# A change to a kernel

A Trainium2 kernel in Tile. Each change is traced through the code before it is run; then its result is given, and at the end why.

## The inputs

From the reference program:

~~~python
D_MODEL = 1024
BATCH = 1
SEQ = 512
DEPTH = 1
ATTN_HEADS = 8
ATTN_KV_HEADS = 2
ATTN_HEAD_DIM = 128
IDX_HEADS = 4
IDX_HEAD_DIM = 64
TOPK_MAX = 256
Q_BLOCK = 128
ROPE_THETA = 500000.0
ROPE_FRACTION = 4
SSD_EXPAND = 2
SSD_D_INNER = SSD_EXPAND * D_MODEL
SSD_HEAD_DIM = 64
SSD_HEADS = SSD_D_INNER // SSD_HEAD_DIM
SSD_GROUPS = 4
SSD_STATE = 128
SSD_CONV = 4
SSD_CHUNK = 128
SSD_CONV_CH = SSD_D_INNER + 2 * SSD_GROUPS * SSD_STATE
MEM_LEN = 256
MEM_HEADS = 4
MEM_HEAD_DIM = D_MODEL // MEM_HEADS
PEER_HEADS = 8
PEER_N_KEYS = 128
PEER_N_EXPERTS = PEER_N_KEYS * PEER_N_KEYS
PEER_KEY_DIM = 128
PEER_TOPK = 16
PEER_TOKEN_BLOCK = 128
N_BRANCHES = 2
EPS = 1e-6
IN_SPLIT_SIZES = (
    ATTN_HEADS * ATTN_HEAD_DIM,
    ATTN_KV_HEADS * ATTN_HEAD_DIM,
    ATTN_KV_HEADS * ATTN_HEAD_DIM,
    IDX_HEADS * IDX_HEAD_DIM,
    IDX_HEAD_DIM,
    IDX_HEADS,
    SSD_D_INNER,
    SSD_CONV_CH,
    SSD_HEADS,
    N_BRANCHES * D_MODEL,
)
DEPTH_2 = 2
DIFF_HEADS = 4
def setup_inputs(seed=0):
    out = dict(first_inputs(seed))
    for name, value in second_inputs(seed + 1).items():
        if name != "x":
            out[name + "_2"] = value
    for name, value in third_inputs(seed + 2).items():
        if name != "x":
            out[name + "_3"] = value
    return out
def setup_inputs(seed=0):
    import zlib
    import numpy as np
    out = dict(_drawn_inputs(seed))
    spreads = {}
    factors = {}
    for name, (base, spread) in spreads.items():
        noise = np.random.default_rng([zlib.crc32(name.encode()), seed]).standard_normal(out[name].shape)
        drawn = base * np.exp(spread * noise) if base else spread * noise
        out[name] = __import__('jax').numpy.asarray(drawn.astype(out[name].dtype))
    for name, factor in factors.items():
        out[name] = (out[name] * factor).astype(out[name].dtype)
    return out
~~~

## The kernel

This version passes the check below. Parts that the changes do not touch are left out, as marked.

~~~python
import math
from contextlib import ExitStack, contextmanager
import numpy as np
import concourse.bass as bass
import concourse.tile as tile
from concourse import mybir
F32 = mybir.dt.float32
F32R = mybir.dt.float32r
BF16 = mybir.dt.bfloat16
I32 = mybir.dt.int32
U32 = mybir.dt.uint32
AF = mybir.ActivationFunctionType
ALU = mybir.AluOpType
AX = mybir.AxisListType
PSUM = bass.MemoryType.PSUM
DRAM = bass.MemoryType.DRAM
NEG = -1.0e30
T = 512
NT = 4
D = 1024
def make_consts():
# ... lines 22 to 27 left out
    out["c_sq"] = np.stack([ident, triu, negm], axis=1).reshape(128, 384)
# ... lines 29 to 56 left out
    out["c_d12"] = np.concatenate([d1, d2], axis=1).astype(f)
    out["c_iota"] = np.broadcast_to(np.arange(128, dtype=f)[None], (128, 128)).astype(f)
# ... lines 59 to 67 left out
def pack(I):
# ... lines 69 to 73 left out
    for n in ("norm_mix_g", "norm_cross_g", "norm_mem_g", "norm_ffn_g", "dt_bias", "a_log", "d_skip", "ssd_norm_g"):
# ... lines 75 to 78 left out
    g["w_idx"] = tpack(np.concatenate([w[:, 1536:1860], w[:, 6980:7012]], axis=1), 356)
# ... lines 80 to 83 left out
    for q in range(4):
        cols += list(range(q * 512, q * 512 + 512)) + list(range(2048 + q * 128, 2048 + q * 128 + 128))
        cols += list(range(2560 + q * 128, 2560 + q * 128 + 128))
    cols = np.array(cols)
    g["w_xbc"] = fpack(xbc[:, cols])
    cw = np.concatenate([a["conv_w"][0][:, 0, :], a["conv_b"]], axis=0)[:, cols]
# ... lines 90 to 92 left out
    ws = a["w_ssd_branch"][0].reshape(4, 512, 1024)
    g["w_ssd_branch"] = np.stack([
        fpack(ws[q]).reshape(4, 2, 128, 4, 128).transpose(0, 2, 1, 3, 4) for q in range(4)])
    g["w_out"] = tpack(a["w_out"][0], 512)
    g["w_cross_q"] = fpack(a["w_cross_q"][0])
    g["w_cross_k"] = fpack(a["w_cross_kv"][0][:, :1024])
    g["w_cross_v"] = tpack(a["w_cross_kv"][0][:, 1024:], 512)
    g["w_cross_out"] = tpack(a["w_cross_out"][0], 512)
# ... lines 101 to 106 stand in the diff
    g["w_even_f"] = fpack(np.concatenate([w[:, :1024], w[:, 1536:]], axis=1))
    g["w_even_v"] = tpack(w[:, 1024:1536], 512)
    g["diff_lambda"] = a["diff_lambda_2"][0].reshape(1, 256)
    g["diff_subln_g"] = a["diff_subln_g_2"]
    g["conv_w_2"] = a["conv_w_2"][0].reshape(3, 4, 128).transpose(2, 1, 0)
    g["w_out_even"] = tpack(a["w_out_even_2"][0], 512)
    g["w_odd"] = tpack(a["w_in_odd_2"][0], 512)
# ... lines 114 to 130 left out
    g["mla_norm"] = np.concatenate([a["mla_q_norm_3"], a["mla_kv_norm_3"]], axis=1)
# ... lines 132 to 140 left out
    for n in ("mla", "dil", "mem"):
        g[f"w_br_{n}"] = fpack(a[f"w_br_{n}_3"][0]).reshape(4, 2, 128, 4, 128).transpose(0, 2, 1, 3, 4)
    g["w_o"] = tpack(a["w_o_3"][0], 512)
    g["ln3"] = np.concatenate([a[f"ln{i}_{s}_3"] for i in (1, 2, 3) for s in ("g", "b")], axis=0)
    g.update(make_consts())
    return {k: np.ascontiguousarray(v) for k, v in g.items()}
class Build:
# ... lines 148 to 154 stand in the diff
        self.wsp = p("wsplit", 5)
# ... lines 156 to 161 stand in the diff
        self.ident, self.triu, self.negm = sq[:, 0], sq[:, 1], sq[:, 2]
        self.mhalf = self.const.tile([128, 16], F32, name="mhalf")
        nc.vector.memset(self.mhalf, -0.5)
    @contextmanager
    def pools(self, **kw):
        with ExitStack() as st:
            ps = {}
            for name, spec in kw.items():
                bufs, side = spec if isinstance(spec, tuple) else (spec, None)
                k = {"side": side} if side else {}
# ... lines 172 to 180 stand in the diff
        return (pool.tile(shape, F32R, name=tag + "h", tag=tag + "h"),
                pool.tile(shape, F32R, name=tag + "l", tag=tag + "l"))
    def split(self, h, l, src):
        self.nc.scalar.activation(h, src, AF.Copy)
        self.nc.vector.tensor_sub(l, src, h.bitcast(F32))
    def wload(self, src, k, n):
        raw = self.raw.tile([128, 1024], F32, name="wr", tag="wr")
        rv = raw[:, :k * n].rearrange("p (k n) -> p k n", k=k)
        self.nc.sync.dma_start(rv, src)
        h, l = self.pair(self.wsp, [128, 1024], "w")
        self.split(h[:, :k * n], l[:, :k * n], raw[:, :k * n])
        return (h[:, :k * n].rearrange("p (k n) -> p k n", k=k),
                l[:, :k * n].rearrange("p (k n) -> p k n", k=k))
    def mm3(self, ps, a, b, start, stop):
        mm = self.nc.tensor.matmul
        mm(ps, a[0], b[0], start=start, stop=False)
        mm(ps, a[0], b[1], start=False, stop=False)
# ... lines 198 to 209 stand in the diff
        for i in blocks:
            ws = [self.wload(wd[i, j], 2, nw) for j in range(kt // 2)]
            for t in tts:
                ps = self.psum()
                for k in range(kt):
                    w = ws[k // 2]
                    c = slice(t * 128, t * 128 + 128)
                    self.mm3(ps[:, :nw], (x[0][:, xk + k, c], x[1][:, xk + k, c]),
                             (w[0][:, k % 2], w[1][:, k % 2]), k == 0, k == kt - 1)
                evac(i, t, ps[:, :nw])
                yield
    def lin_f(self, *a, **k):
        for _ in self.g_lin_f(*a, **k):
            pass
    def lin_t(self, *a, **k):
        for _ in self.g_lin_t(*a, **k):
            pass
    def weave(self, main, fill, per):
        due = 0.0
        for _ in main:
            due += per
            while due >= 1.0:
                due -= 1.0
                next(fill, None)
        for _ in fill:
            pass
    def bcast(self, pool, src, n, tag, eng=None):
        t = pool.tile([128, n], F32, name=tag, tag=tag)
        (eng or self.nc.sync).dma_start(t, src[0].partition_broadcast(128))
        return t
    def xa(self):
        return self.pair(self.xap, [128, 8, 512], "xa")
    def dtile(self, shape, dt=F32):
        self.n_dram += 1
        return self.dram.tile(shape, dt, name=f"scratch{self.n_dram}")
    def transposes(self, srcs, rows=128):
        ps = self.psum("pt")
        for i, s in enumerate(srcs):
            self.nc.tensor.transpose(ps[:rows, i * 128:(i + 1) * 128], s, self.ident)
        return ps[:rows, :len(srcs) * 128]
    def rstd(self, ss, n, eps, w=1):
        r = self.sm(w, f"rstd{w}")
        self.nc.gpsimd.tensor_scalar(r, ss, 1.0 / n, eps, op0=ALU.mult, op1=ALU.add)
        self.nc.gpsimd.tensor_tensor(r, r, self.mhalf[:, :w], op=ALU.pow)
        return r
    def sumsq(self, pool, src, n, out=None):
        j = pool.tile([128, n], BF16, name="junk", tag="junk")
        ss = self.sm(1, "ss") if out is None else out
        self.nc.scalar.activation(j, src, AF.Square, accum_out=ss)
        return ss
    def to_f(self, src, dst, t, nk=8, k0=0):
        for h in range(0, nk, 4):
            m = min(4, nk - h)
            ps = self.transposes([src[:, (h + i) * 128:(h + i + 1) * 128] for i in range(m)])
# ... lines 264 to 273 stand in the diff
        r = self.rstd(self.sumsq(pool, f, D), D, eps)
        y = pool.tile([128, D], F32, name="xn", tag="xn")
        self.nc.vector.scalar_tensor_tensor(y, f, r, g, op0=ALU.mult, op1=ALU.mult)
        self.nc.vector.tensor_add(x[:, t], x[:, t], y)
    def layer_norm(self, src, dst, g, b, eps=1e-5):
        nc = self.nc
# ... lines 280 to 284 left out
        r = self.rstd(mv[:, 1:2], 1, eps)
        nc.vector.scalar_tensor_tensor(dst, src, mv[:, 0:1], g, op0=ALU.subtract, op1=ALU.mult)
        nc.vector.scalar_tensor_tensor(dst, dst, r, b, op0=ALU.mult, op1=ALU.add)
    def softmax(self, p, lg, scale, normalize=True):
        nc = self.nc
        m, s, r = self.sm(1, "smm"), self.sm(1, "sms"), self.sm(1, "smr")
        nc.vector.tensor_reduce(m, lg, axis=AX.X, op=ALU.max)
        nc.vector.tensor_scalar(m, m, -scale, None, op0=ALU.mult)
        nc.scalar.activation(p, lg, AF.Exp, bias=m, scale=scale, accum_out=s)
        nc.vector.reciprocal(r, s)
        if normalize:
            nc.vector.tensor_scalar(p, p, r, None, op0=ALU.mult)
        return s, r
    def rope(self, pool, v, nh, half, cos, sin, tag):
# ... lines 299 to 302 left out
        for d, (u, w) in zip(ts, ((x1, c), (x2, s), (x2, c), (x1, s))):
            nc.vector.tensor_tensor(d, u, w, op=ALU.mult)
        nc.vector.tensor_sub(x1, ts[0], ts[1])
        nc.vector.tensor_add(x2, ts[2], ts[3])
    def ffn(self, x, name, evac):
        nc, A = self.nc, self.A
        g, u, d = A["ffn_g" + name], A["ffn_u" + name], A["ffn_d" + name]
        with self.pools(ffp=2, fft=3) as (fp, ft):
            for lo in range(0, 22, 4):
                n = min(4, 22 - lo)
                f = self.pair(fp, [128, 4, 512], "f")
                for i in range(n):
                    sg = ft.tile([128, 512], F32, name="sg")
                    pr = ft.tile([128, 512], F32, name="pr")
                    self.lin_f(x, 8, g, [lo + i], lambda _, ps: nc.scalar.activation(sg, ps, AF.Silu))
                    self.lin_f(x, 8, u, [lo + i], lambda _, ps: nc.vector.tensor_mul(pr, sg, ps))
                    self.split(f[0][:, i], f[1][:, i], pr)
                for h in range(2):
                    ws = [self.wload(d[h, lo // 2 + j], 2, 512) for j in range(n // 2)]
                    for t in range(NT):
                        ps = self.psum()
                        c = slice(t * 128, t * 128 + 128)
                        for k in range(n):
                            w = ws[k // 2]
                            self.mm3(ps, (f[0][:, k, c], f[1][:, k, c]), (w[0][:, k % 2], w[1][:, k % 2]),
                                     k == 0, k == n - 1)
                        evac(t, h, lo == 0, ps)
    def t5_tiles(self, pool):
        nc, A = self.nc, self.A
        out = []
        with self.pools(t5=2) as tp:
# ... lines 334 to 339 left out
            for h in range(4):
                ps = self.psum()
# ... lines 342 to 344 left out
                d = self.dtile([128 * 384])
# ... lines 346 to 348 left out
                out.append(b)
# ... lines 350 to 352 left out
    def diff_mix(self, x, mix, bias, c31):
        nc, A = self.nc, self.A
        with self.pools(da=1, dw=1, dq=2, ds=6, dt=3) as (da, dw, dq, ds, dtp):
            dl = self.bcast(dw, A["diff_lambda"], 256, "dl")
# ... lines 357 to 360 left out
            nc.vector.tensor_reduce(lam2, pr, axis=AX.X, op=ALU.add)
# ... lines 362 to 365 left out
            nc.vector.tensor_scalar(nlam, nlam, -linit, None, op0=ALU.add)
            gs = self.bcast(da, A["diff_subln_g"], 128, "subln")
            nc.vector.tensor_scalar(gs, gs, 1.0 - linit, None, op0=ALU.mult)
# ... lines 369 to 373 left out
            def heads(h):
                q, k = self.pair(dq, [128, 512], "dq"), self.pair(dq, [128, 512], "dk")
                qk[h] = q, k
                yield from self.g_lin_f(x, 8, w, [h], lambda _, ps: self.split(q[0], q[1], ps))
                yield from self.g_lin_f(x, 8, w, [4 + h], lambda _, ps: self.split(k[0], k[1], ps))
            def gated_conv(i):
                z = dw.tile([128, 512], F32, name="gcz")
                y = dw.tile([128, 512], F32, name="gcy")
                yield from self.g_lin_f(x, 8, w, [12 + i], lambda _, ps: nc.scalar.activation(z, ps, AF.Copy))
                yield from self.g_lin_f(x, 8, w, [16 + i], lambda _, ps: nc.vector.tensor_mul(z, z, ps))
                nc.vector.tensor_scalar(y, z, cw[:, i, 2:3], None, op0=ALU.mult)
                for s in (1, 2):
                    nc.vector.scalar_tensor_tensor(y[:, s:], z[:, :512 - s], cw[:, i, 2 - s:3 - s], y[:, s:],
                                                   op0=ALU.mult, op1=ALU.add)
                yield from self.g_lin_f(x, 8, w, [8 + i], lambda _, ps: nc.vector.tensor_mul(y, y, ps))
                self.split(mix[0][:, 4 + i], mix[1][:, 4 + i], y)
            def attention(h):
                q, k = qk.pop(h)
                a = dq.tile([128, 4, 128], F32, name="ao")
                for qb in range(NT):
                    n = (qb + 1) * 128
                    c = slice(qb * 128, n)
                    ps = []
                    for m in range(2):
                        r = slice(64 * m, 64 * m + 64)
                        l = self.psum("pa")
                        w1 = max(n, 256)
                        self.mm3(l[:, :w1], (q[0][r, c], q[1][r, c]), (k[0][r, :w1], k[1][r, :w1]), True, True)
                        lg = ds.tile([128, 512], F32, name="lg")
                        w0 = max(0, n - 256)
                        if w0:
                            nc.vector.tensor_scalar(lg[:, :w0], l[:, :w0], 0.125, c31[:, h:h + 1], op0=ALU.mult, op1=ALU.add)
                        nc.vector.scalar_tensor_tensor(lg[:, w0:n], l[:, w0:n], 0.125, bias[h][:, 256 - (n - w0):],
                                                       op0=ALU.mult, op1=ALU.add)
                        ps.append((lg, self.softmax(lg[:, :n], lg[:, :n], 1.0, normalize=False)))
                    (p0, (s0, r0)), (p1, (_, r1)) = ps
                    nc.vector.scalar_tensor_tensor(r1, s0, nlam, r1, op0=ALU.mult, op1=ALU.mult)
                    nc.vector.scalar_tensor_tensor(p0[:, :n], p1[:, :n], r1, p0[:, :n], op0=ALU.mult, op1=ALU.add)
                    pt = dtp.tile([128, 512], F32, name="dpt")
                    nc.scalar.activation(pt[:, :n], self.transposes([p0[:, s * 128:s * 128 + 128] for s in range(qb + 1)]), AF.Copy)
                    o = self.psum("po")
                    for s in range(qb + 1):
                        sc, hc = slice(s * 128, s * 128 + 128), slice(h * 128, h * 128 + 128)
                        self.mm1(o[:, :128], pt[:, sc], v[:, s, hc], s == 0, s == qb)
                    nc.scalar.activation(a[:, qb], o[:, :128], AF.Copy, scale=r0)
                    yield
# ... lines 420 to 422 left out
                nc.vector.tensor_reduce(ss, sq, axis=AX.X, op=ALU.add)
# ... lines 424 to 426 left out
                self.split(mix[0][:, h], mix[1][:, h], self.transposes([a[:, t] for t in range(NT)]))
            self.lin_t(x, 8, A["w_even_v"], [0], 512, lambda _, t, ps: nc.scalar.activation(v[:, t], ps, AF.Copy))
            for _ in heads(0):
                pass
            def fill():
                for h in range(4):
                    if h < 3:
                        yield from heads(h + 1)
                    yield from gated_conv(h)
            def main():
                for h in range(4):
                    yield from attention(h)
            self.weave(main(), fill(), 1.34)
    def second_block(self, x):
        nc, A = self.nc, self.A
# ... lines 442 to 445 left out
        for layer in range(2):
# ... lines 447 to 450 left out
            xa = self.xa()
# ... lines 452 to 457 left out
            with self.pools(mixp=1) as mp:
# ... lines 459 to 465 left out
                with self.pools(nrm=2, ng=1) as (nrm, ng):
                    g = self.bcast(ng, g2[4 * layer + 1:4 * layer + 2], D, "g")
                    f = ng.tile([128, 4, D], F32, name="f")
                    def evac(i, t, ps):
# ... lines 470 to 474 left out
            xa = self.xa()
            with self.pools(accp=1) as ap:
# ... lines 477 to 479 left out
                acc = ap.tile([128, 4, D], F32, name="acc")
                def evac(t, h, first, ps):
# ... lines 482 to 491 left out
    def sgu_mix(self, x):
        nc, A = self.nc, self.A
        with self.pools(sg=1, sw=2) as (sg, sw):
# ... lines 495 to 506 left out
            def ev(i, t, ps):
                nc.scalar.activation(v[:, t, (i - 2) * 512:(i - 1) * 512], ps, AF.Gelu)
                if i == 3:
                    self.layer_norm(v[:, t], v[:, t], lg, lb)
                    self.split(vp[0][:, t], vp[1][:, t], v[:, t])
# ... lines 512 to 516 left out
            for g in range(8):
                c = slice(g * 128, g * 128 + 128)
                ps = self.psum()
                pv = ps.rearrange("p (n c) -> p n c", n=4)
# ... lines 521 to 542 left out
    def g_gates(self, x, pool, wd, tiles, gd):
        def ev(i, ps):
            o = pool.tile([128, 512], F32, name="fo")
            self.nc.scalar.activation(o, ps, AF.Sigmoid)
            self.nc.sync.dma_start(gd[i], o)
        yield from self.g_lin_f(x, 8, wd, tiles, ev)
    def dilated(self, x, out, gates):
        nc, A = self.nc, self.A
        sc = 128.0 ** -0.5
        with self.pools(dc=1, dq=2, dl=3) as (dc, dq, dl):
# ... lines 553 to 568 left out
            def attention(h):
                q0, k0, q12, k12, v = qkv.pop(h)
                slope = 2.0 ** (-8.0 * (h + 1) / 12.0)
                for r in range(NT):
# ... lines 573 to 581 left out
                    pt = dl.tile([128, 768], F32, name="pt3")
# ... lines 583 to 594 left out
    def mla(self, x, out, fill):
        nc, A = self.nc, self.A
        with self.pools(ma=1, mb=2) as (ma, mb), ExitStack() as st:
# ... lines 598 to 603 left out
            with self.pools(mc=1, md=2) as (mc, md):
                g = self.bcast(mc, A["mla_norm"], 512, "mlag")
                ct = mc.tile([128, 4, 544], F32, name="ct")
                def ev(i, t, ps):
                    nc.scalar.activation(ct[:, t, i * 272:(i + 1) * 272], ps, AF.Copy)
                    if i == 0:
                        return
                    y = md.tile([128, 512], F32, name="cn")
                    for b in range(2):
                        c = slice(256 * b, 256 * b + 256)
                        r = self.rstd(self.sumsq(md, ct[:, t, c], 256), 256, 1e-5)
                        nc.vector.scalar_tensor_tensor(y[:, c], ct[:, t, c], r, g[:, c], op0=ALU.mult, op1=ALU.mult)
                    self.to_f(y, cf, t, nk=4)
                    nc.vector.tensor_copy(kr[:, t], ct[:, t, 512:544])
                    self.rope(mb, kr[:, t:t + 1], 1, 16, cs[:, 0, t], cs[:, 1, t], "rk")
# ... lines 619 to 621 left out
            def main():
                for hb in range(2):
# ... lines 624 to 629 left out
                    def evk(i, t, ps):
                        pv = ps.rearrange("p (h e) -> p h e", h=4)
# ... lines 632 to 636 left out
                    for h in range(4):
# ... lines 638 to 642 left out
                        qt, kt = qk
                        for t in range(NT):
# ... lines 645 to 648 left out
                            _, r = self.softmax(p, ps, sc, normalize=False)
                            pt = mp.tile([128, 512], F32, name="mpt")
# ... lines 651 to 660 left out
    def mem_side(self, pool, src, wk, nk, wv, nv, g=None):
        nc = self.nc
        kt = self.pair(pool, [128, nk, 256], "memk")
        v = self.pair(pool, [128, 2, 512 * nv], "memv")
        with self.pools(msa=1, msb=2) as (ma, mb):
# ... lines 666 to 679 left out
    def mem_attention(self, q, kt, v, out, heads, tiles, scale):
        nc = self.nc
        with self.pools(pta=2, ptb=6) as (pa, pb):
            for h in range(heads):
                pt = self.pair(pa, [128, 2, 512], "mempt")
# ... lines 685 to 702 left out
    def third_block(self, x):
        nc, A = self.nc, self.A
        alpha = 2.0 ** 0.25
        def half_ffn(name):
            xa = self.xa()
# ... lines 708 to 710 left out
            def evac(t, h, first, ps):
# ... lines 712 to 721 left out
        xa = self.xa()
# ... lines 723 to 727 left out
        gd, md = self.dtile([24, 128, T]), self.dtile([2, 8, 128, T])
        wg = A["w_gates3"]
        with self.pools(fl3=4) as fl, ExitStack() as rst:
            def keep(b):
# ... lines 732 to 737 left out
            with self.pools(bro=1) as bo:
# ... lines 739 to 741 left out
                with self.pools(mm=1) as mp:
                    kt, v = self.mem_side(mp, A["mem_3"], A["w_mem_k"], 4, A["w_mem_v"], 1)
# ... lines 744 to 756 left out
            with norm(1) as ln:
                def evac(i, t, ps):
# ... lines 759 to 769 left out
        nc, A = self.nc, self.A
# ... lines 771 to 801 left out
    def dsa(self, x, ad):
        nc, A = self.nc, self.A
        sc = 128.0 ** -0.5
        with self.pools(sa=1, sb=2, sd=4) as (sa, sb, sd):
# ... lines 806 to 811 left out
            def ev(i, t, ps):
                if i < 2:
                    nc.scalar.activation(qk[:, t, i * 512:(i + 1) * 512], ps, AF.Copy)
                    self.rope(sa, qk[:, t, i * 512:(i + 1) * 512].rearrange("p (h e) -> p h e", e=128), 4, 16,
                              cos[:, t, :16], sin[:, t, :16], "rq")
                    return
                nc.scalar.activation(qk[:, t, 1024:], ps[:, :256], AF.Copy)
                nc.scalar.activation(v[:, t], ps[:, 256:], AF.Copy)
                self.rope(sa, qk[:, t, 1024:].rearrange("p (h e) -> p h e", e=128), 2, 16,
                          cos[:, t, :16], sin[:, t, :16], "rk")
# ... lines 822 to 865 left out
            kt = self.pair(sa, [128, 2, 512], "kt")
# ... lines 867 to 869 left out
            for qb in range(NT):
                n = (qb + 1) * 128
                for g in range(2):
# ... lines 873 to 878 left out
                    for j in range(4):
# ... lines 880 to 885 left out
                        pt = sd.tile([128, 512], F32, name="spt")
# ... lines 887 to 894 left out
    def mix_inputs(self, x, pool, xbcd, zd):
        nc, A = self.nc, self.A
        cv = pool.tile([128, 24, 5], F32, name="convw", bufs=1)
        nc.sync.dma_start(cv, A["conv"])
        def store(f, d):
            def ev(*a):
                o = pool.tile([128, 512], F32, name="fo")
                nc.scalar.activation(o, a[-1], f)
                nc.sync.dma_start(d(*a[:-1]), o)
# ... lines 904 to 930 left out
    def ssd(self, acc, xbcd, zd, scale):
        nc, A = self.nc, self.A
        with self.pools(ea=1, eb=2) as (ea, eb):
# ... lines 934 to 950 left out
            at = ea.tile([32, 512], F32, name="acst")
            nc.vector.tensor_copy(at, self.transposes([acs[:, c] for c in range(4)], 32))
            ad = self.dtile([32, 512])
            nc.sync.dma_start(ad, at)
# ... lines 955 to 957 left out
            def prepare(g, c):
                h8, cc = slice(g * 8, g * 8 + 8), slice(c * 128, c * 128 + 128)
# ... lines 960 to 972 left out
                ps = self.psum("pa")
# ... lines 974 to 986 left out
                if c < 3:
# ... lines 988 to 994 left out
                    ps = self.psum("pa")
# ... lines 996 to 1004 left out
            for n, (g, c) in enumerate(steps):
                if n < 15:
                    prepare(*steps[n + 1])
                cf, z, xt, dec, xd, y, sc, cd = ready.pop((g, c))
                h8, cc = slice(g * 8, g * 8 + 8), slice(c * 128, c * 128 + 128)
                if c == 0:
                    ng = self.bcast(ea, A["ssd_norm_g"][:, g * 512:(g + 1) * 512], 512, "ssdg")
                    yp = self.pair(ea, [128, 4, 512], "yp")
                yd = self.psum("po")
# ... lines 1014 to 1016 left out
                if c:
                    yo = self.psum("pa")
# ... lines 1019 to 1030 left out
                nc.gpsimd.tensor_mul(yv, yv, ng)
                self.to_f(yv, yp, c, nk=4)
                yield
                if c < 3:
                    continue
                for i in range(0, 8, 2):
                    w = self.wload(A["w_ssd_branch"][g, i // 2].rearrange("p a k n -> p (a k) n"), 8, 128)
                    for j in range(2):
                        ps = self.psum()
                        for k in range(4):
                            self.mm3(ps, (w[0][:, 4 * j + k], w[1][:, 4 * j + k]), (yp[0][:, k], yp[1][:, k]), k == 0, k == 3)
                        if g == 0:
                            nc.vector.tensor_copy(acc[:, i + j], ps)
                        else:
                            nc.vector.tensor_add(acc[:, i + j], acc[:, i + j], ps)
            s4 = self.sm(4, "ss4")
            nc.vector.tensor_reduce(s4, ssq, axis=AX.X, op=ALU.add)
            nc.vector.tensor_copy(scale, self.rstd(s4, 2048, 1e-6, 4))
    def first_mix(self):
        nc, A = self.nc, self.A
        xa = self.xa()
        with self.pools(nrm=2, ng=1) as (nrm, ng):
            g = self.bcast(ng, A["norm_mix_g"], D, "g")
            xi = ng.tile([128, 4, D], F32, name="xi")
            for t in range(NT):
                nc.sync.dma_start(xi[:, t], A["x"][t * 128:t * 128 + 128])
            self.rms_f(nrm, xi, g, xa)
        xbcd, zd, gd = self.dtile([24, 128, T]), self.dtile([4, 4, 128, 512]), self.dtile([16, 128, T])
        ad = self.dtile([8, 128, T])
        with ExitStack() as lst:
            dp, fl = lst.enter_context(self.pools(dtp=1, fl=4))
            self.dtr = dp.tile([128, 4, 32], F32, name="dtr")
            rs = dp.tile([128, 4], F32, name="rs")
            self.weave(self.dsa(xa, ad), self.mix_inputs(xa, fl, xbcd, zd), 40 / 46)
            acc = lst.enter_context(self.pools(acc1=1)).tile([128, 8, 512], F32, name="acc1")
            self.weave(self.ssd(acc, xbcd, zd, rs), self.g_gates(xa, fl, A["w_gates"], range(16), gd), 1.0)
            rd = self.dtile([T])
            nc.sync.dma_start(rd.rearrange("(c p) -> p c", p=128), rs)
            rb, mpool = lst.enter_context(self.pools(g2=1, mp1=1))
            rb = rb.tile([128, T], F32, name="rb")
            nc.sync.dma_start(rb, rd.partition_broadcast(128))
            at = self.xa()
            for k in range(8):
                r = fl.tile([128, 512], F32, name="fo")
                nc.sync.dma_start(r, ad[k])
                self.split(at[0][:, k], at[1][:, k], r)
            mp = self.pair(mpool, [128, 8, 512], "mp1")
            def ev(i, ps):
                s, u = (fl.tile([128, 512], F32, name="fo") for _ in range(2))
                nc.sync.dma_start(s, gd[8 + i])
                nc.sync.dma_start(u, gd[i])
                nc.gpsimd.tensor_mul(s, s, rb)
                nc.gpsimd.tensor_mul(s, s, acc[:, i])
                nc.vector.tensor_mul(u, u, ps)
                nc.vector.tensor_add(s, s, u)
                self.split(mp[0][:, i], mp[1][:, i], s)
            self.lin_f(at, 8, A["w_attn_branch"], range(8), ev)
            x = self.ctx.enter_context(self.pools(xp=(1, "right"))).tile([128, 4, D], F32, name="x")
            for t in range(NT):
# ... lines 1090 to 1092 left out
    def open_x(self):
        return self.ctx.enter_context(self.pools(xp=1)).tile([128, 4, D], F32, name="x")
    def residual(self, x):
        def evac(i, t, ps):
            o = x[:, t, i * 512:(i + 1) * 512]
            self.nc.vector.tensor_add(o, o, ps)
        return evac
    def cross(self, x):
        nc, A = self.nc, self.A
        with self.pools(cr=1) as cr:
            kt, v = self.mem_side(cr, A["mem"], A["w_cross_k"], 8, A["w_cross_v"], 2, A["norm_mem_g"])
            xa = self.xa()
            with self.pools(nrm=2, ng=1) as (nrm, ng):
                g = self.bcast(ng, A["norm_cross_g"], D, "g")
                self.rms_f(nrm, x, g, xa)
            q = self.pair(cr, [128, 8, 512], "cq")
            self.lin_f(xa, 8, A["w_cross_q"], range(8), lambda i, ps: self.split(q[0][:, i], q[1][:, i], ps))
            out = self.xa()
            for _ in self.mem_attention(q, kt, v, out, 4, 2, 256.0 ** -0.5):
                pass
# ... lines 1113 to 1168 stand in the diff
            keys = pool.tile([128, 8, 128], F32, name="keys")
            nc.sync.dma_start(keys, A["keys"][half])
            for j in range(8):
                i = 8 * half + j
                q = pool.tile([128, T], F32, name="pq")
                self.lin_f(x, 8, A["w_peer_q"], [i], lambda _, ps: nc.scalar.activation(q, ps, AF.Copy))
                ps = self.psum("pa")
                for t in range(NT):
                    c = slice(t * 128, t * 128 + 128)
                    self.mm1(ps[:, c], q[:, c], keys[:, j])
                s = pool.tile([128, NT, 128], F32, name="psc")
                nc.scalar.activation(s, ps.rearrange("p (t k) -> p t k", t=NT), AF.Copy)
                for t in range(NT):
                    self.top16(s[:, t], vals[:, t, i], idx[:, t, i])
    def top16(self, s, vals, idx):
        nc = self.nc
        nc.vector.max(vals[:, :8], s)
        nc.vector.max_index(idx[:, :8], vals[:, :8], s)
# ... lines 1187 to 1193 stand in the diff
            for t in range(NT):
                sc = pa.tile([128, 8, 16], F32, name="sc")
                ci = pa.tile([128, 8, 16], U32, name="ci")
                for h in range(8):
                    cand = pb.tile([128, 16, 16], F32, name="cand")
                    nc.vector.tensor_tensor(cand, vals[:, t, 2 * h, :, None].to_broadcast([128, 16, 16]),
                                            vals[:, t, 2 * h + 1, None, :].to_broadcast([128, 16, 16]), op=ALU.add)
                    self.top16(cand.rearrange("p a b -> p (a b)"), sc[:, h], ci[:, h])
                    yield
                g = pa.tile([128, 8, 16], F32, name="g")
# ... lines 1204 to 1206 left out
                nc.vector.tensor_reduce(s8, g, axis=AX.X, op=ALU.add)
                nc.vector.reciprocal(s8, s8)
                nc.vector.tensor_mul(g, g, s8[:, :, None].to_broadcast([128, 8, 16]))
                es = []
                ib = pa.tile([128, 16, 16], BF16, name="ib")
                nc.vector.tensor_copy(ib, idx[:, t])
                ibv = ib.rearrange("p (h two) i -> p h two i", two=2)
                for k in range(2):
                    pi = pa.tile([128, 8, 16], U32, name="pi")
                    nc.vector.tensor_scalar(pi, ci, *((4, None) if k == 0 else (15, None)),
                                            op0=ALU.logical_shift_right if k == 0 else ALU.bitwise_and)
                    pf = pa.tile([128, 8, 16], BF16, name="pf")
                    nc.vector.tensor_copy(pf, pi)
                    yield
                    e = pa.tile([128, 128], F32, name=f"e{k}")
                    for q in range(2):
                        hs = slice(4 * q, 4 * q + 4)
                        oh = pa.tile([128, 4, 16, 16], BF16, name="oh")
                        nc.vector.tensor_tensor(oh.rearrange("p h a b -> p (h a) b"),
                                                pf[:, hs].rearrange("p h a -> p (h a)")[:, :, None].to_broadcast([128, 64, 16]),
                                                io16[:, None, :].to_broadcast([128, 64, 16]), op=ALU.is_equal)
                        yield
                        for h in range(4):
                            nc.vector.tensor_tensor(oh[:, h], oh[:, h], ibv[:, 4 * q + h, k, None, :].to_broadcast([128, 16, 16]), op=ALU.mult)
# ... lines 1231 to 1238 stand in the diff
                for i in range(3):
                    nc.vector.tensor_copy(gwp[i][:, c], rem)
# ... lines 1241 to 1247 stand in the diff
                        oa = pb.tile([128, 4, 128], BF16, name="oa")
                        ob = pb.tile([128, 4, 128], BF16, name="ob")
                        for o, k in ((oa, 0), (ob, 1)):
                            nc.vector.tensor_tensor(o, iob[:, None, :].to_broadcast([128, 4, 128]),
                                                    eab[:, k, tok, None].to_broadcast([128, 4, 128]), op=ALU.is_equal)
                        ps = self.psum("pa")
                        obs = []
                        for i in range(3):
                            og = pb.tile([128, 4, 128], BF16, name=f"og{i}")
                            nc.gpsimd.tensor_tensor(og, ob, gwp[i][:, tok, None].to_broadcast([128, 4, 128]), op=ALU.mult)
                            obs.append(og)
# ... lines 1259 to 1262 left out
                        yield
                    nc.sync.dma_start(gd[u], gs)
    def first_block(self):
        nc, A = self.nc, self.A
# ... lines 1267 to 1269 left out
        with self.pools(nrm=2, ng=1) as (nrm, ng):
            g = self.bcast(ng, A["norm_final_g"], D, "g")
            for t in range(NT):
                r = self.rstd(self.sumsq(nrm, x[:, t], D), D, 1e-6)
                nc.vector.scalar_tensor_tensor(x[:, t], x[:, t], r, g, op0=ALU.mult, op1=ALU.mult)
        return x
def body(tc, A, out, stages=(1, 2, 3)):
    with ExitStack() as ctx:
        b = Build(tc, A, out, ctx)
        if 1 in stages:
            x = b.first_block()
        else:
            x = b.open_x()
            for t in range(NT):
# ... lines 1284 to 1288 left out
        else:
            v = out.rearrange("(c p) d -> p c d", p=128) if stages == (1,) else out.rearrange("(p c) d -> p c d", c=4)
            for t in range(NT):
                tc.nc.sync.dma_start(v[:, t], x[:, t])
def kernel(**inputs):
# ... lines 1294 to 1298 left out
    aps = {n: nc.dram_tensor(n, a.shape, mybir.dt.from_np(a.dtype), kind="ExternalInput").ap() for n, a in arrays.items()}
    out = nc.dram_tensor("out", (T, D), F32, kind="ExternalOutput").ap()
# ... lines 1301 to 1303 left out
    return r.results[0]["out"].reshape(1, T, D)
~~~

## The check

Each version is built for the chip and then run in the instruction-level simulator with its race detector on. The run must end, and the outputs must be finite and agree with the reference within bounds. A version can fail by a data race, a semaphore race, a deadlock, NaN or inf, wrong values, a read of memory that it has not written, or a refusal by the build. The simulator fills memory that was never written with NaN and refuses most reads of bytes that still belong to an earlier tile. Tile gives a tile its slot at its first write; tiles of one tag take their slots in the order in which the code first writes them, while other ready work may be reordered; a deadlock over slots is found when the kernel is built.

## Change 1, to the kernel above

~~~diff
--- before.py
+++ after.py
@@ -101,6 +101,7 @@
     g["w_peer_q"] = fpack(a["w_peer_q"][0])
     g["keys"] = a["peer_sub_keys"][0].reshape(2, 8, 128, 128).transpose(0, 3, 1, 2)
     g["peer_u"] = a["peer_u"][0].reshape(128, 128, 8, 128).transpose(0, 3, 2, 1)
+    g["peer_ur"] = a["peer_u"][0]
     g["peer_v"] = a["peer_v"][0].reshape(128, 128, 1024)
     g["rel_bias"] = a["rel_bias_2"]
     w = a["w_in_even_2"][0]
@@ -148,7 +149,6 @@
     def __init__(self, tc, A, out, ctx):
         self.tc, self.nc, self.A, self.out, self.ctx = tc, tc.nc, A, out, ctx
         p = lambda name, bufs, **k: ctx.enter_context(tc.tile_pool(name=name, bufs=bufs, **k))
-        self.ps_pool = p("ps", 8, space=PSUM)
         self.dram = p("dram", 1, space=DRAM)
         self.const = p("const", 1)
         self.raw = p("wraw", 3)
@@ -156,6 +156,8 @@
         self.small = p("small", 8)
         self.xap = p("xap", 1)
         self.n_dram = 0
+        self.ps_open = ctx.enter_context(ExitStack())
+        self.banks(pl=3, pa=2, po=1, pt=2)
         nc = self.nc
         sq = self.const.tile([128, 3, 128], F32, name="c_sq")
         nc.sync.dma_start(sq, A["c_sq"].rearrange("p (a b) -> p a b", a=3))
@@ -172,9 +174,13 @@
                 ps[name] = st.enter_context(
                     self.tc.tile_pool(name=name, bufs=bufs, reuse_waits="tile", **k))
             yield [ps[n] for n in kw] if len(ps) > 1 else ps[next(iter(kw))]
-    BANKS = {"pl": 3, "pa": 2, "po": 1, "pt": 2}
+    def banks(self, **kinds):
+        self.ps_open.close()
+        self.kinds = kinds
+        self.ps_pool = self.ps_open.enter_context(
+            self.tc.tile_pool(name="ps", bufs=8, space=PSUM, reuse_waits="tile"))
     def psum(self, kind="pl"):
-        return self.ps_pool.tile([128, 512], F32, name=kind, tag=kind, bufs=self.BANKS[kind])
+        return self.ps_pool.tile([128, 512], F32, name=kind, tag=kind, bufs=self.kinds[kind])
     def sm(self, n, tag, dt=F32):
         return self.small.tile([128, n], dt, name=tag, tag=tag)
     def pair(self, pool, shape, tag):
@@ -198,12 +204,13 @@
         mm(ps, a[1], b[0], start=False, stop=stop)
     def mm1(self, ps, a, b, start=True, stop=True):
         self.nc.tensor.matmul(ps, a, b, start=start, stop=stop)
-    def g_lin_f(self, x, kt, wd, tiles, evac, n=512):
+    def g_lin_f(self, x, kt, wd, tiles, evac, n=512, c0=0):
+        c = slice(c0, c0 + n)
         for i in tiles:
             w = self.wload(wd[i], kt, 128)
             ps = self.psum()
             for k in range(kt):
-                self.mm3(ps[:, :n], (w[0][:, k], w[1][:, k]), (x[0][:, k, :n], x[1][:, k, :n]), k == 0, k == kt - 1)
+                self.mm3(ps[:, :n], (w[0][:, k], w[1][:, k]), (x[0][:, k, c], x[1][:, k, c]), k == 0, k == kt - 1)
             evac(i, ps[:, :n])
             yield
     def g_lin_t(self, x, kt, wd, blocks, nw, evac, tts=range(NT), xk=0):
@@ -264,10 +271,10 @@
             pv = ps.rearrange("p (k t) -> p k t", k=m)
             c = slice(t * 128, t * 128 + 128)
             self.split(dst[0][:, k0 + h:k0 + h + m, c], dst[1][:, k0 + h:k0 + h + m, c], pv)
-    def rms_f(self, pool, x, g, dst, eps=1e-6, tiles=range(NT)):
+    def rms_f(self, pool, x, g, dst, eps=1e-6, tiles=range(NT), keep={}):
         for t in tiles:
             r = self.rstd(self.sumsq(pool, x[:, t], D), D, eps)
-            y = pool.tile([128, D], F32, name="xn", tag="xn")
+            y = keep[t] if t in keep else pool.tile([128, D], F32, name="xn", tag="xn")
             self.nc.vector.scalar_tensor_tensor(y, x[:, t], r, g, op0=ALU.mult, op1=ALU.mult)
             self.to_f(y, dst, t)
     def post_rms(self, pool, f, g, x, t, eps=1e-6):
@@ -1113,56 +1120,114 @@
             self.lin_t(out, 8, A["w_cross_out"], [0, 1], 512, self.residual(x))
     def peer(self, x):
         nc, A = self.nc, self.A
-        xa = self.xa()
-        with self.pools(nrm=2, ng=1) as (nrm, ng):
-            g = self.bcast(ng, A["norm_ffn_g"], D, "g")
-            self.rms_f(nrm, x, g, xa)
-        act = self.dtile([128, 128, T])
-        gd = self.dtile([16, 128, 128, 32])
-        with self.pools(pk=1) as pk:
-            eab = pk.tile([128, 2, T], BF16, name="eab")
-            gw = pk.tile([128, T], F32, name="gwt")
-            gwp = [pk.tile([128, T], BF16, name=f"gwp{i}") for i in range(3)]
-            iob = pk.tile([128, 128], BF16, name="iob")
-            vals = pk.tile([128, NT, 16, 16], F32, name="vals")
-            idx = pk.tile([128, NT, 16, 16], U32, name="idx")
-            with self.pools(uo=3, tk=2) as (uo, tk):
-                iof = tk.tile([128, 128], F32, name="iof")
-                nc.sync.dma_start(iof, A["c_iota"])
-                nc.vector.tensor_copy(iob, iof)
-                self.peer_scores(xa, vals, idx, tk)
-                fill = self.peer_select(vals, idx, eab, gw, gwp, iob, gd)
-                for e in range(128):
-                    def ev(_, ps):
-                        o = uo.tile([128, T], F32, name="uo")
-                        nc.scalar.activation(o, ps, AF.Gelu)
-                        nc.sync.dma_start(act[e], o)
-                    self.lin_f(xa, 8, A["peer_u"], [e], ev)
-                    for _ in range(2):
-                        next(fill, None)
-                for _ in fill:
+        n = T - 128
+        split = 76
+        act = self.dtile([split, 128, n])
+        gd = self.dtile([12, 128, 128, 32])
+        with self.pools(ps=1, gt=4, gj=2) as (sp, gp, gj):
+            xa = self.xa()
+            xr = sp.tile([128, D], F32, name="xr")
+            with self.pools(nrm=2, ng=1) as (nrm, ng):
+                g = self.bcast(ng, A["norm_ffn_g"], D, "g")
+                self.rms_f(nrm, x, g, xa, keep={0: xr})
+            sel = {k: sp.tile([128, 128], d, name=f"sel_{k}") for k, d in (("g", F32), ("e", I32), ("d", F32))}
+            def row(table, k):
+                r = gp.tile([128, D], F32, name="row")
+                nc.gpsimd.indirect_dma_start(
+                    out=r, out_offset=None, in_=table,
+                    in_offset=bass.IndirectOffsetOnAxis(ap=sel["e"][:, k:k + 1], axis=0))
+                return r
+            def gathered(ahead=3):
+                w = sel["d"]
+                for table in (A["peer_ur"], A["peer_v"].rearrange("a b d -> (a b) d")):
+                    rows = [row(table, k) for k in range(ahead)]
+                    for k in range(128):
+                        if k + ahead < 128:
+                            rows.append(row(table, k + ahead))
+                        r = rows.pop(0)
+                        if table is A["peer_ur"]:
+                            j = gj.tile([128, D], BF16, name="gjunk")
+                            nc.vector.scalar_tensor_tensor(j, r, 1.0, xr, op0=ALU.mult, op1=ALU.mult,
+                                                           accum_out=w[:, k:k + 1])
+                        else:
+                            nc.vector.scalar_tensor_tensor(x[:, 0], r, w[:, k:k + 1], x[:, 0], op0=ALU.mult, op1=ALU.add)
+                        yield
+                    if table is A["peer_ur"]:
+                        nc.scalar.activation(w, w, AF.Gelu)
+                        nc.vector.tensor_mul(w, w, sel["g"])
+            sparse = gathered()
+            due = [0.0]
+            def step(gen, rate):
+                due[0] += rate
+                while due[0] >= 1.0:
+                    due[0] -= 1.0
+                    next(gen, None)
+            with self.pools(pk=1) as pk:
+                eab = pk.tile([128, 2, n], BF16, name="eab")
+                gw = pk.tile([128, n], F32, name="gwt")
+                gwp = [pk.tile([128, n], BF16, name=f"gwp{i}") for i in range(3)]
+                iob = pk.tile([128, 128], BF16, name="iob")
+                vals = pk.tile([128, NT, 16, 16], F32, name="vals")
+                idx = pk.tile([128, NT, 16, 16], U32, name="idx")
+                with self.pools(tk=2) as tk:
+                    iof = tk.tile([128, 128], F32, name="iof")
+                    nc.sync.dma_start(iof, A["c_iota"])
+                    nc.vector.tensor_copy(iob, iof)
+                    self.peer_scores(xa, vals, idx, tk)
+                with self.pools(uo=3) as uo:
+                    fill = self.peer_select(vals, idx, eab, gw, gwp, iob, gd, sel)
+                    for e in range(split):
+                        def ev(_, ps):
+                            o = uo.tile([128, n], F32, name="uo")
+                            nc.scalar.activation(o, ps, AF.Gelu)
+                            nc.sync.dma_start(act[e], o)
+                        self.lin_f(xa, 8, A["peer_u"], [e], ev, n=n, c0=128)
+                        for _ in range(self.RF):
+                            next(fill, None)
+                        if e >= self.E0:
+                            step(sparse, self.RA)
+                    for _ in fill:
+                        pass
+            self.banks(pl=2, pv=6)
+            acc = [self.psum("pv") for _ in range(6)]
+            order = list(range(split, 128)) + list(range(split))
+            with self.pools(vg=2, va=2, vw=4) as (vg, va, vw):
+                gts, ats, ws = {}, {}, {}
+                def first(e):
+                    if e % 4 == 0:
+                        gts[e // 4] = gt = vg.tile([128, 12, 4, 32], F32, name="gt")
+                        nc.sync.dma_start(gt, gd[:, :, e:e + 4].rearrange("c b a t -> b c a t"))
+                        ats[e // 4] = at = va.tile([128, 4, n], F32, name="at")
+                        if e < split:
+                            nc.sync.dma_start(at, act[e:e + 4].rearrange("a b t -> b a t"))
+                    a, gt = ats[e // 4][:, e % 4], gts[e // 4][:, :, e % 4]
+                    if e >= split:
+                        self.lin_f(xa, 8, A["peer_u"], [e], lambda _, ps: nc.scalar.activation(a, ps, AF.Gelu), n=n, c0=128)
+                    av = a.rearrange("p (c t) -> p c t", t=32)
+                    nc.gpsimd.tensor_mul(av, av, gt)
+                    ws[e] = w = self.pair(vw, [128, n], "pw")
+                    self.split(w[0], w[1], a)
+                def second(i, e):
+                    w = ws.pop(e)
+                    v = self.wload(A["peer_v"][e][:, None, :], 1, 1024)
+                    for t in range(3):
+                        for h in range(2):
+                            c, hc = slice(t * 128, t * 128 + 128), slice(h * 512, h * 512 + 512)
+                            self.mm3(acc[2 * t + h], (w[0][:, c], w[1][:, c]), (v[0][:, 0, hc], v[1][:, 0, hc]), i == 0, i == 127)
+                for i in range(128 + 2):
+                    if i < 128:
+                        first(order[i])
+                    if i >= 2:
+                        second(i - 2, order[i - 2])
+                    step(sparse, self.RB if i < 128 - split else self.RC)
+                for _ in sparse:
                     pass
-        with self.pools(vg=2, va=2, vw=2) as (vg, va, vw):
-            for a in range(0, 128, 4):
-                gt = vg.tile([128, 16, 4, 32], F32, name="gt")
-                nc.sync.dma_start(gt, gd[:, :, a:a + 4].rearrange("c b a t -> b c a t"))
-                at = va.tile([128, 4, T], F32, name="at")
-                nc.sync.dma_start(at, act[a:a + 4].rearrange("a b t -> b a t"))
-                w = self.pair(vw, [128, 4, T], "pw")
-                vs = []
-                for i in range(4):
-                    nc.vector.tensor_mul(at[:, i].rearrange("p (c t) -> p c t", t=32),
-                                         at[:, i].rearrange("p (c t) -> p c t", t=32), gt[:, :, i])
-                    self.split(w[0][:, i], w[1][:, i], at[:, i])
-                    vs.append(self.wload(A["peer_v"][a + i][:, None, :], 1, 1024))
-                for t in range(NT):
-                    for h in range(2):
-                        ps = self.psum()
-                        for i in range(4):
-                            c, hc = slice(t * 128, t * 128 + 128), slice(h * 512, h * 512 + 512)
-                            self.mm3(ps, (w[0][:, i, c], w[1][:, i, c]), (vs[i][0][:, 0, hc], vs[i][1][:, 0, hc]), i == 0, i == 3)
-                        o = x[:, t, h * 512:h * 512 + 512]
-                        nc.vector.tensor_add(o, o, ps)
+            for t in range(3):
+                for h in range(2):
+                    o = x[:, t + 1, h * 512:h * 512 + 512]
+                    nc.vector.tensor_add(o, o, acc[2 * t + h])
+        self.banks(pl=3, pa=2, po=1, pt=2)
+    RF, E0, RA, RB, RC = 2, 10, 1.0, 1.9, 1.2
     def peer_scores(self, x, vals, idx, pool):
         nc, A = self.nc, self.A
         for half in range(2):
@@ -1187,7 +1252,7 @@
         nc.vector.match_replace(out=s, in_to_replace=vals[:, :8], in_values=s, imm_value=-3.0e38)
         nc.vector.max(vals[:, 8:], s)
         nc.vector.max_index(idx[:, 8:], vals[:, 8:], s)
-    def peer_select(self, vals, idx, eab, gw, gwp, iob, gd):
+    def peer_select(self, vals, idx, eab, gw, gwp, iob, gd, sel):
         nc = self.nc
         with self.pools(pa=1, pb=2, pg=2) as (pa, pb, pg):
             io16 = iob[:, :16]
@@ -1231,8 +1296,13 @@
                         nc.vector.tensor_reduce(e[:, 64 * q:64 * q + 64], oh.rearrange("p h a b -> p (h a) b"), axis=AX.X, op=ALU.add)
                         yield
                     es.append(e)
+                if t == 0:
+                    nc.vector.tensor_copy(sel["g"], g.rearrange("p h s -> p (h s)"))
+                    nc.vector.scalar_tensor_tensor(es[0], es[0], 128.0, es[1], op0=ALU.mult, op1=ALU.add)
+                    nc.vector.tensor_copy(sel["e"], es[0])
+                    continue
                 tr = self.transposes([es[0], es[1], g.rearrange("p h s -> p (h s)")])
-                c = slice(t * 128, t * 128 + 128)
+                c = slice(t * 128 - 128, t * 128)
                 nc.vector.tensor_copy(eab[:, :, c], tr[:, :256].rearrange("p (k t) -> p k t", k=2))
                 rem = gw[:, c]
                 nc.vector.tensor_copy(rem, tr[:, 256:384])
@@ -1241,7 +1311,7 @@
                     if i < 2:
                         nc.vector.tensor_sub(rem, rem, gwp[i][:, c])
                 yield
-                for u in range(4 * t, 4 * t + 4):
+                for u in range(4 * t - 4, 4 * t):
                     gs = pg.tile([128, 128, 32], F32, name="gs")
                     for v in range(0, 32, 4):
                         tok = slice(32 * u + v, 32 * u + v + 4)
~~~

### Trace

1. Hunks in order.
 - `pack`: new input `peer_ur = a["peer_u"][0]`.
 - `__init__`: the PSUM pool moves into `banks()` under `ps_open`. `psum` takes its `bufs` from `self.kinds`.
 - `g_lin_f`: column start `c0`.
 - `rms_f`: `keep` supplies the destination tile.
 - `peer`: token tile 0 goes through row gathers (`xr`, `sel`, tags `row`, `gjunk`). Tiles 1 to 3 go through the dense path at 384 columns, accumulating in six `pv` banks.
 - `peer_select`: tile 0 writes `sel`; the others shift by 128 columns and 4 chunks.

2. PSUM count. The first set, 3+2+1+2, is 8 tiles of [128,512] F32. Each is 2048 bytes, one bank, so 8 banks. The second set, `pl=2, pv=6`, is again 8. Is a missing kind requested in the second set? After `self.banks(pl=2, pv=6)` the calls are `self.psum("pv")` and the `lin_f` default `pl`. `transposes` (`pt`) and `pa` occur in `peer_select`, which is drained by `for _ in fill: pass` beforehand, and `gathered` takes no PSUM. The old kinds return at the end of `peer`.

3. Does closing the PSUM pool while SBUF pools opened later stay open break stack order? It is the only PSUM pool, so within its own memory the order holds. The starting code already closes `lst` while the right-side `x` pool, entered later, lives on. The new pool has `reuse_waits="tile"`, so a bank is retaken once its old tile is finished. The name `ps` is also used by an SBUF pool here; no printed line keys anything on it except the separate local dict in `pools`.

4. Is `sel["e"]` written before the first gather reads it? For t=0, the generator yields 8 times over heads, then per `k` once after `pf` and twice per `q`: 5, so 10 for both. That makes 18, and the `sel` writes run in the 19th `next`. With `RF=2`, e=0 covers nexts 1 and 2, and e=9 covers 19 and 20. `if e >= self.E0` starts stepping at e=10, after that trip's fills. Three lines, 1204 to 1206, are left out; even two yields there would put the write at next 21, still ahead of the step at e=10. Code order is therefore writer then reader, and Tile adds the wait.

5. Expert numbering. `es[0]*128 + es[1]` is at most 16383, exact in F32 and converted exactly to I32. `peer_u` reshapes to (a, b, 8, 128), and the dense path uses a for `oa` (k=0) and b for `ob`, so the row is a*128+b. `"a b d -> (a b) d"` gives the same numbering for `peer_v`. Columns of `es` are (h, s), as in `g.rearrange("p h s -> p (h s)")`, so gate and index agree. A partition is a token of tile 0, matching `xr` and `x[:, 0]`.

6. Gather slots. Four slots for `row`. At k=0 rows 0,1,2 exist and row 3 is added: four live. At k=1, row 4 takes row 0's slot, whose reader was issued at k=0. At k=64 the set is 64 to 67; from k=125 nothing is added. The second table starts after row 127 is consumed in code. For a reused slot each gather waits on an earlier Vector read, so no slot cycle forms. Gathers are issued from GpSimd, the engine the Trainium skill's DMA page assigns to indirect DMA, and their destinations are SBUF.

7. Gather arithmetic. The first pass writes `w[:, k:k+1]` for k=0..127 by `accum_out`, filling every column before `Gelu` reads `w`; `w` is then multiplied by `sel["g"]`. The junk output is BF16 while the accumulator is F32. All inputs start at partition 0, so the differing-quadrant hazard of the Vector page does not arise. Whether `accum_out` of this operation sums products is not stated by the Trainium skill; this remains the least documented operand. `table is A["peer_ur"]` holds, since the tuple carries the same object from the dict, and the second entry is a new object.

8. Sparse progress. e=10..75 gives 66 steps; 52 trips at 1.9 give about 98, crossing from the dot phase to the add phase; 78 trips at 1.2 give about 93. The total passes 256, and `for _ in sparse` drains any rest before the pools close.

9. Dense columns. `slice(128, 512)` of `xa` gives 384 columns into `ps[:, :384]`. `peer_scores` retains the full 512. For t=1, `c` is 0:128 and u is 0..3; for t=3, 256:384 and 8..11. `tok` for u=11, v=28 ends at 384, the width of `eab` and `gwp`. `gd` has 12 chunks, all written. Lines 1259 to 1262 are left out; nothing printed makes them depend on absolute u.

10. Second dense phase. The order starts at 76, a multiple of 4, so `first(76)` creates `gt` and `at`. For e>=76 each `at` slice is written by Gelu before `tensor_mul` reads it; for e<76 the DMA reads `act[e:e+4]`, all written through e=75. The 12x32 views match 384 columns. GpSimd sees SBUF operands only. `pw` lags by two: three live of four slots. `gt`/`at` buffers are used through `first` only, two deep.

11. Accumulation. `second(0,76)` starts all six banks, each with its own `first_mm`; `second(127,75)` stops them. Could an interleaved `pl` group clear their bits? The PSUM page limits clearing to the written bank, and `pl` occupies two other banks. The Vector adds read `acc[2*t+h]` into `x[:, t+1]`, while the sparse path owns `x[:, 0]`, so no columns are shared.

12. Space, peak phase, in KiB per partition. Const 1.6, raw 12, split 40, `xap` 32, `x` 16, small about 4: 105.6. `xr` and `sel` 5.5, rows 16, junk 4: 131.1. `pk` is 13824 bytes: 144.6. `uo` 4.5: 149.1. Select pools about 6+12+32: 199 against about 208. `tk` is closed before `uo` opens. The later phase, 131+36, is smaller.

13. Weighing. Ordering, indices, banks and slots all close. The riskiest new access is the indirect read through `sel["e"]`, closed by `if e >= self.E0` against the 19th `next`. Residual doubt sits on `accum_out` and on reopening the PSUM pool. The forecast is a pass.

Verdict before the run: it passes the check (chance of passing: 77 in 100).

### Result

The version passed the check.

## Why change 1 passed

A near version read memory that it had not written, or went out of bounds:

~~~text
RuntimeError: Attempt to read data for sbuf tensor sel_e_7927 (id: 1203) accessed memory that's potentially conflicting with
  - memkh_6284 (line 187, 
~~~

From that version to this one:

~~~diff
--- before.py
+++ after.py
@@ -1228,5 +1228,5 @@
                     nc.vector.tensor_add(o, o, acc[2 * t + h])
         self.banks(pl=3, pa=2, po=1, pt=2)
-    RF, E0, RA, RB, RC = 2, 8, 1.0, 1.9, 1.2
+    RF, E0, RA, RB, RC = 2, 10, 1.0, 1.9, 1.2
     def peer_scores(self, x, vals, idx, pool):
         nc, A = self.nc, self.A
~~~

The place where the change could most easily have broken is the order in which two Python generators are advanced. `gathered` reads `sel["e"]` through `IndirectOffsetOnAxis`, while `peer_select` writes it at t=0 with `nc.vector.tensor_copy(sel["e"], es[0])`. The calls to `next` fix which is traced first, and Tile can make a read wait only for a write that the code has already issued.

At t=0 the printed lines yield 8 times over heads and 5 times for each of two `k`, so 18. The write runs in the 19th `next`. `RF` is 2, so trip e=8 makes calls 17 and 18, and e=9 makes 19 and 20.

With `E0` at 8 the first `step` came after call 18. At rate 1.0 it starts `gathered` at once, and the first `row` reads `sel["e"]` before any write. Tile gives a slot at first write, so those bytes still belonged to an earlier tile. The message names both: `sel_e_7927` and `memkh_6284`.

With `E0` at 10, `if e >= self.E0` holds the first gather until call 22 is done. The rule comes from the check's text and Tile's slot rule; the count comes from the code.

On a chip. No chip run of this version is shown, and a pass in the simulator leaves that open.

The trace in hindsight. The forecast was right. Step 4 decided it: it put the write at the 19th `next`, and the near version's failure at e=8 agrees. Step 4 allowed for the left-out lines after `g` is created, and the two runs bound them: the write falls after call 18 and no later than call 22. Step 9 rested on left-out matmul lines. The pass settles, for the checker only, the doubts on `accum_out` and on reopening the PSUM pool.

To carry over. When a change interleaves generators by hand-tuned counts, count the yields before the producer's write and confirm that the consumer's first `next` comes after that call in code order.
